# A change to a kernel

A Trainium2 kernel in Tile for eight cores. Each change is traced through the code before it is run; then its result is given, and at the end why.

## The inputs

From the reference program:

~~~python
D_MODEL = 1024
BATCH = 1
SEQ = 1024
DEPTH = 2
CHUNK = 64
N_A_LAYERS = DEPTH // 2
N_B_LAYERS = DEPTH - N_A_LAYERS
A_HEADS = 8
A_HEAD_K = 128
A_HEAD_V = 128
A_QK_WIDTH = A_HEADS * A_HEAD_K
A_V_WIDTH = A_HEADS * A_HEAD_V
A_CONV = 4
A_CONV_WIDTH = 2 * A_QK_WIDTH + A_V_WIDTH
A_IN_WIDTH = 2 * A_QK_WIDTH + 2 * A_V_WIDTH + 2 * A_HEADS
B_HEADS = 16
B_HEAD_DIM = 64
B_WIDTH = B_HEADS * B_HEAD_DIM
LEFT_CHUNKS = 8
BAND = (LEFT_CHUNKS + 1) * CHUNK
REL_CLIP = 256
FFN_DIM = 2816
FFN_CONV = 3
EPS = 1e-6
NEG_INF = -1e30
kernel_name = "yoco_gdn_chunkattn_convffn"
_drawn_inputs = setup_float32
def setup_float32(seed: int = 0) -> dict:
    key = jax.random.key(0)
    ks = jax.random.split(key, 22)
    def nrm(k, shape, scale):
        return jax.random.normal(k, shape, jnp.float32) * scale
    dt = jnp.exp(jax.random.uniform(ks[5], (N_A_LAYERS, A_HEADS), jnp.float32,
                                    minval=math.log(1e-3), maxval=math.log(1e-1)))
    return {
        "x": nrm(ks[0], (BATCH, SEQ, D_MODEL), 1.0),
        "a_norm": 1.0 + nrm(ks[1], (N_A_LAYERS, D_MODEL), 0.02),
        "a_w_in": nrm(ks[2], (N_A_LAYERS, D_MODEL, A_IN_WIDTH), D_MODEL ** -0.5),
        "a_conv": nrm(ks[3], (N_A_LAYERS, A_CONV, A_CONV_WIDTH), A_CONV ** -0.5),
        "a_A_log": jnp.log(jax.random.uniform(ks[4], (N_A_LAYERS, A_HEADS), jnp.float32, minval=1.0, maxval=16.0)),
        "a_dt_bias": dt + jnp.log(-jnp.expm1(-dt)),
        "a_out_norm": 1.0 + nrm(ks[6], (N_A_LAYERS, A_HEAD_V), 0.02),
        "a_w_out": nrm(ks[7], (N_A_LAYERS, A_V_WIDTH, D_MODEL), A_V_WIDTH ** -0.5),
        "kv_norm": 1.0 + nrm(ks[8], (D_MODEL,), 0.02),
        "w_kv": nrm(ks[9], (D_MODEL, 2 * B_WIDTH), D_MODEL ** -0.5),
        "b_norm": 1.0 + nrm(ks[10], (N_B_LAYERS, D_MODEL), 0.02),
        "b_w_q": nrm(ks[11], (N_B_LAYERS, D_MODEL, B_WIDTH), D_MODEL ** -0.5),
        "b_rel_bias": nrm(ks[12], (N_B_LAYERS, B_HEADS, 2 * REL_CLIP + 1), 0.1),
        "b_w_out": nrm(ks[13], (N_B_LAYERS, B_WIDTH, D_MODEL), B_WIDTH ** -0.5),
        "f_norm": 1.0 + nrm(ks[14], (DEPTH, D_MODEL), 0.02),
        "f_w_up": nrm(ks[15], (DEPTH, D_MODEL, 2 * FFN_DIM), D_MODEL ** -0.5),
        "f_conv": nrm(ks[16], (DEPTH, FFN_CONV, 2 * FFN_DIM), FFN_CONV ** -0.5),
        "f_conv_b": nrm(ks[17], (DEPTH, 2 * FFN_DIM), 0.01),
        "f_w_down": nrm(ks[18], (DEPTH, FFN_DIM, D_MODEL), FFN_DIM ** -0.5),
        "final_norm": 1.0 + nrm(ks[19], (D_MODEL,), 0.02),
    }
def setup_float32(seed=0):
    import zlib
    import numpy as np
    out = dict(_drawn_inputs(seed))
    spreads = {}
    factors = {'a_out_norm': 4.458,
     'kv_norm': 8.0,
     'b_norm': 8.0,
     'b_rel_bias': 7.741,
     'f_norm': 2.961,
     'f_conv_b': 6.054,
     'final_norm': 2.838}
    for name, (base, spread) in spreads.items():
        noise = np.random.default_rng([zlib.crc32(name.encode()), seed]).standard_normal(out[name].shape)
        drawn = base * np.exp(spread * noise) if base else spread * noise
        out[name] = __import__('jax').numpy.asarray(drawn.astype(out[name].dtype))
    for name, factor in factors.items():
        out[name] = (out[name] * factor).astype(out[name].dtype)
    return out
def setup_inputs():
    return {k: jnp.asarray(v).astype(jnp.bfloat16) for k, v in setup_float32(0).items()}
~~~

## The kernel

This version passes the check below. Parts that the changes do not touch are left out, as marked.

~~~python
import math
import numpy as np
import concourse.bass as bass
from concourse import mybir
F16 = mybir.dt.float16
F32 = mybir.dt.float32
BF = mybir.dt.bfloat16
I32 = mybir.dt.int32
A = mybir.ActivationFunctionType
O = mybir.AluOpType
AX = mybir.AxisListType
G8 = [list(range(8))]
EPS = 1e-6
# ... lines 14 to 22 left out
def _consts():
    j = np.arange(128)[:, None]
    i = np.arange(128)[None, :]
    ident = (j == i).astype(np.float16)
# ... lines 27 to 37 left out
    ones = np.ones((128, 128), np.float16)
    c16 = np.concatenate([ident] + lv + [ms, mi, sel.reshape(128, 1024), ones], axis=1)
    tri = (j <= i).astype(np.float32)
    c32 = np.concatenate([tri, np.ones((128, 128), np.float32)], axis=1)
    return c16, c32
def run(*gens):
    for g in gens:
        for _ in g:
            pass
def take(g, n):
    for _ in range(n):
        if next(g, 0) is not None:
            return
def mix(a, b, na=1, nb=1):
    end = object()
    la = lb = True
    while la or lb:
        for _ in range(na if la else 0):
            if next(a, end) is end:
                la = False
                break
        for _ in range(nb if lb else 0):
            if next(b, end) is end:
                lb = False
                break
def drive(a, b, na=1, nb=1):
    end = object()
    while True:
        for _ in range(na):
            if next(a, end) is end:
                return
        for _ in range(nb):
            next(b, end)
def mix2(a, b):
    live = [a, b]
    while live:
        for g in list(live):
            try:
                next(g)
# ... lines 77 to 82 stand in the diff
def chain(*gens):
    for g in gens:
        yield from g
class K:
    def __init__(self, tc, ins, outs):
        self.tc, self.nc, self.ins, self.out = tc, tc.nc, ins, outs[0]
    def bc(self, ap, shape):
        return ap.to_broadcast(shape)
# ... lines 91 to 100 stand in the diff
        V.tensor_scalar(y[:].bitcast(I32), x.bitcast(I32), -0.5, 1597463007.0, op0=O.mult, op1=O.add)
        V.tensor_scalar(xh[:], x, -0.5, None, op0=O.mult)
# ... lines 103 to 109 stand in the diff
        y = pool.tile(shape, F32, name="lny", tag=tag + "y")
        e = pool.tile(shape, F32, name="lne", tag=tag + "e")
        d = pool.tile(shape, F32, name="lnd", tag=tag + "d")
        V.tensor_scalar(y[:], x.bitcast(I32), math.log(2) * 2.0**-23, -(127 - 0.043) * math.log(2), op0=O.mult, op1=O.add)
        self.nc.scalar.activation(e[:], y[:], A.Exp)
        yield
        V.tensor_tensor(d[:], x, e[:], op=O.subtract)
        V.tensor_tensor(e[:], x, e[:], op=O.add)
        V.reciprocal(e[:], e[:])
        V.tensor_tensor(d[:], d[:], e[:], op=O.mult)
        V.scalar_tensor_tensor(y[:], d[:], 2.0, y[:], op0=O.mult, op1=O.add)
        return y
# ... lines 122 to 128 stand in the diff
        yield
        ps = self.px()([128, 64], F32)
        for k in range(8):
            nc.tensor.matmul(ps[:], self.ones[:], sq[:, k, :], start=(k == 0), stop=(k == 7))
# ... lines 133 to 139 stand in the diff
        n = len(ktiles)
        for m in range(8):
            for i, (wi, si) in enumerate(ktiles):
                nc.tensor.matmul(ps[:, m, :], wi(m), si, start=(i == 0), stop=(i == n - 1))
# ... lines 144 to 157 stand in the diff
        self.exchange(xg, hn, h, repeat="R p k f -> S p k R f")
        self.xg[h] = xg
        yield
    def ffn_up(self, l, h):
        nc, xg = self.nc, self.xg[h]
        V, S, T = nc.vector, nc.scalar, nc.tensor
# ... lines 164 to 166 left out
        for t in range(3):
            m = 128 if t < 2 else 96
            for gv in range(2):
                ut = gv * 3 + t
                ps = self.pm.tile([128, 512], F32, name="mm")
                c0 = gv * 352 + t * 128
                for k in range(8):
                    T.matmul(ps[:m], wu[:, k, c0 : c0 + m], xg[:, k, :, :], start=(k == 0), stop=(k == 7))
# ... lines 175 to 179 left out
                S.activation(u[:m, 2:514], ps[:m], A.Copy)
                y = self.fw.tile([128, 512], F32, name="fy%d" % gv)
                S.activation(y[:m], ps[:m], A.Identity, bias=cw[:m, ut, 3:4], scale=cw[:m, ut, 2:3])
                if h == 0:
                    V.tensor_copy(halo[:m], u[:m, 512:514])
                V.scalar_tensor_tensor(y[:m], u[:m, 1:513], cw[:m, ut, 1:2], y[:m], op0=O.mult, op1=O.add)
                if gv == 0:
                    V.scalar_tensor_tensor(y[:m], u[:m, 0:512], cw[:m, ut, 0:1], y[:m], op0=O.mult, op1=O.add)
                    yg = y
                else:
                    s = self.fw.tile([128, 512], F16, name="fs", bufs=2)
                    S.activation(s[:m], yg[:m], A.Silu)
                    yv = self.fw.tile([128, 512], F16, name="fv", bufs=2)
                    V.scalar_tensor_tensor(yv[:m], u[:m, 0:512], cw[:m, ut, 0:1], y[:m], op0=O.mult, op1=O.add)
# ... lines 194 to 196 left out
        self.exchange(ag, a, h, rearrange="R p t (S f) -> S p R t f")
        self.fag[h] = ag
        yield
    def ffn_down(self, l, h):
        wd, ag = self.wd[l], self.fag[h]
        kt = []
        for R in range(8):
            for t in range(3):
                kk = 128 if t < 2 else 96
                kt.append((lambda m, R=R, t=t, kk=kk: wd[:kk, R, t, m * 128 : m * 128 + 128], ag[:kk, R, t, :]))
        yield from self.proj_residual(h, kt, 1)
    def load_up(self, l, pool):
        nc, ins, pid = self.nc, self.ins, self.pid
        wu = self.wu[l] = pool.tile([128, 8, 704], BF, name="wu%d" % l)
        src = ins["f_w_up"][l].rearrange("(k p) c -> p k c", p=128)
        return [(wu[:, :, gv * 352 : gv * 352 + 352], src[:, :, bass.ds(pid * 352 + gv * 2816, 352)], wu[:, 0, gv * 352 : gv * 352 + 1]) for gv in range(2)]
    def load_ffn_consts(self, l):
        nc, ins, pid = self.nc, self.ins, self.pid
        g = self.fg[l] = self.cst.tile([128, 8], BF, name="fg%d" % l)
        nc.sync.dma_start(out=g[:], in_=ins["f_norm"][l].rearrange("(k p) -> p k", p=128))
        cwb = self.cwb[l] = self.cst.tile([128, 6, 4], BF, name="cwb%d" % l)
        nc.vector.memset(cwb[:], 0.0)
        for gv in range(2):
            base = gv * 2816
            for t in range(3):
                m = 128 if t < 2 else 96
                sl = bass.ds(pid * 352 + (base + t * 128), m)
                nc.sync.dma_start(out=cwb[:m, gv * 3 + t, 0:3], in_=ins["f_conv"][l][:, sl].rearrange("a p -> p a"))
                nc.sync.dma_start(out=cwb[:m, gv * 3 + t, 3:4], in_=ins["f_conv_b"][l][sl].unsqueeze(1))
        self.cw[l] = self.cst.tile([128, 6, 4], F32, name="cw%d" % l)
        u = self.u[l] = self.cst.tile([128, 6, 2], F16, name="halo%d" % l)
        nc.vector.memset(u[:], 0.0)
    def ffn_consts(self, l):
        self.nc.vector.tensor_copy(self.cw[l][:], self.cwb[l][:])
    def load_down(self, l, pool):
        ins = self.ins
        wd = self.wd[l] = pool.tile([128, 8, 3, 1024], BF, name="wd")
        ps = []
        for R in range(8):
            ps.append((wd[:, R, 0:2, :], ins["f_w_down"][l][R * 352 : R * 352 + 256, :].rearrange("(t p) d -> p t d", p=128), wd[:, R, 0, 0:1]))
        ws = ins["f_w_down"][l].rearrange("(r q) d -> q r d", q=352)
        for R in (0, 4):
            ps.append((wd[:96, R : R + 4, 2, :], ws[256:352, R : R + 4], wd[:96, R, 2, 0:1]))
        return ps
    def load_attn_out(self):
        w = self.wo2 = self.wp.tile([128, 8, 1024], BF, name="wo")
        src = self.ins["b_w_out"][0]
        return [(w[:, R : R + 2, :], src[R * 128 : R * 128 + 256, :].rearrange("(r p) d -> p r d", p=128), w[:, R, 0:1]) for R in (0, 2, 4, 6)]
    def now(self, pieces):
        for o, i, _ in pieces:
# ... lines 247 to 252 left out
    def load_a(self, t16, C16, t32, C32):
# ... lines 254 to 256 left out
        xo = self.xo = self.xp.tile([128, 1024], BF, name="xo", bufs=1)
        for h in range(2):
            D(out=xo[h * 64 : h * 64 + 64, :], in_=x2[bass.ds(pid * 64 + h * 512, 64), :])
        D(out=C16[:, 0:128], in_=t16[:, 0:128])
        g = self.ag = cst.tile([128, 8], BF, name="ag")
        D(out=g[:], in_=ins["a_norm"][0].rearrange("(k p) -> p k", p=128))
        D(out=C16[:, 2304:2432], in_=t16[:, 2304:2432])
        raw = self.w16 = self.xp.tile([128, 8, 514], BF, name="w16", bufs=1)
        src = ins["a_w_in"][0].rearrange("(k p) c -> p k c", p=128)
        def w(ty):
            D(out=raw[:, :, ty * 128 : ty * 128 + 128], in_=src[:, :, bass.ds(pid * 128 + ty * 1024, 128)])
        w(1)
        cwb = self.acw = cst.tile([128, 3, 4], BF, name="acw")
        for ty in (1, 0, 2):
            D(out=cwb[:, ty, :], in_=ins["a_conv"][0][:, bass.ds(pid * 128 + ty * 1024, 128)].rearrange("t p -> p t"))
        w(0)
        for s in range(2):
            D(out=raw[:, :, 512 + s : 513 + s], in_=src[:, :, bass.ds(pid + (4096 + 8 * s), 1)])
        sb = self.asb = cst.tile([128, 2], BF, name="asb")
        D(out=sb[:, 0:1], in_=ins["a_A_log"][:].to_broadcast([128, 1]))
        D(out=sb[:, 1:2], in_=ins["a_dt_bias"][:].to_broadcast([128, 1]))
        D(out=C32[:], in_=t32[:])
        ty = [(raw[:, :, t * 128 : t * 128 + 128], src[:, :, bass.ds(pid * 128 + t * 1024, 128)], raw[:, 0, t * 128 : t * 128 + 1]) for t in (2, 3)]
        self.later = ty + [(C16[:, 128:2304], t16[:, 128:2304], C16[:, 128:129])]
        self.dg = cst.tile([128, 3, 4, 128], F16, name="dg")
        onw = self.onwb = cst.tile([128, 1], BF, name="onw")
        D(out=onw[:], in_=ins["a_out_norm"][0].unsqueeze(1))
        self.onw = cst.tile([128, 1], F32, name="onwf")
    def prep_consts(self):
        nc, cst, sb = self.nc, self.cst, self.asb
        self.nA = cst.tile([128, 1], F32, name="nA")
        nc.scalar.activation(self.nA[:], sb[:, 0:1], A.Exp)
# ... lines 289 to 291 left out
    def fold_conv(self, ty, E):
        for t in range(4):
            if E is self.nc.scalar:
                E.activation(self.dg[:, ty, t, :], self.ident[:], A.Copy, scale=self.acw32[:, ty, t : t + 1])
            else:
                E.tensor_scalar(self.dg[:, ty, t, :], self.ident[:], self.acw32[:, ty, t : t + 1], None, op0=O.mult)
    def own_x(self):
        nc = self.nc
        V, S, T = nc.vector, nc.scalar, nc.tensor
# ... lines 301 to 308 left out
        pn = self.pm.tile([128, 8, 128], F16, name="mm")
# ... lines 310 to 316 left out
        for h in range(2):
            xg = self.xg[h] = self.xgp.tile([128, 8, 8, 64], F16, name="xg")
            self.exchange(xg, hn[h], h, repeat="R p k f -> S p k R f")
        pt = self.pt.tile([128, 8, 128], BF, name="tp")
# ... lines 321 to 324 left out
    def fill(self, ps, n):
        for _ in range(n):
            self.nc.tensor.matmul(ps, self.ident[:], self.ident[:], start=True, stop=True)
    def warm(self, src, n):
        ps = self.pm.tile([128, 512], F32, name="mm")
        for _ in range(n):
            self.nc.tensor.matmul(ps[:], self.identb[:], src, start=True, stop=True)
    def in_proj(self, h, tys):
        nc = self.nc
        V, S, T = nc.vector, nc.scalar, nc.tensor
# ... lines 335 to 339 left out
        ps = {}
        for ty in tys:
            if ty == 4:
                ba = self.pg.tile([128, 4, 2], F32, name="pg")
# ... lines 344 to 348 left out
                V.tensor_scalar(v2[:, 1, :], ba[:, :, 1], self.dt[:], None, op0=O.add)
                yield
            elif ty < 4:
                p = ps[ty] = self.pm.tile([128, 512], F32, name="mm")
# ... lines 353 to 356 left out
                if ty == 3:
                    th = self.wk.tile([128, 512], F32, name="th", bufs=1)
                    S.activation(th[:], p[:], A.Tanh, scale=0.5)
                    yield
                    V.scalar_tensor_tensor(self.zs[h][:], th[:], 1.0, p[:], op0=O.add, op1=O.mult)
                else:
                    u = self.ua[:, ty, :]
                    if h == 1:
                        S.activation(u[:, 0:3], u[:, 512:515], A.Copy)
                    if ty == 1:
                        V.tensor_copy(u[:, 3:515], p[:])
                    else:
                        S.activation(u[:, 3:515], p[:], A.Copy)
                    yield
            else:
# ... lines 372 to 379 left out
                S.activation(th[:], pc[:], A.Tanh)
                yield
                dst = self.vs[h][:] if ty == 2 else self.kq[h][:, :, 1 - ty, :]
                V.scalar_tensor_tensor(
                    dst, th[:].rearrange("p (n c) -> p n c", n=4), 1.0, pc[:].rearrange("p (n c) -> p n c", n=4), op0=O.add, op1=O.mult
                )
        yield
    def prep(self, h):
        nc, wk, gp = self.nc, self.wk, self.gp
        V, S, T = nc.vector, nc.scalar, nc.tensor
        v2, kq = self.v2[h], self.kq[h]
        sq = gp.tile([128, 4, 2, 128], F16, name="kqsq", bufs=1)
        V.tensor_tensor(sq[:], kq[:], kq[:], op=O.mult)
        x = wk.tile([128, 4, 4], F32, name="lnx")
        ab = wk.tile([128, 2, 4], F32, name="ab")
        S.activation(ab[:], v2[:], A.Abs)
        S.activation(ab[:], ab[:], A.Exp, scale=-1.0)
        V.tensor_scalar(x[:, 0:2, :], ab[:], 1.0, None, op0=O.add)
        yield
        sc = self.pt.tile([128, 4, 2], F32, name="tp")
        for n in range(4):
            for s in range(2):
                T.matmul(sc[:, n, s : s + 1], sq[:, n, s, :], self.ones[:, 0:1], start=True, stop=True)
        V.tensor_scalar(x[:, 2:4, :], sc[:].rearrange("p n s -> p s n"), EPS, None, op0=O.add)
        L = yield from self.ln(wk, x[:], [128, 4, 4], "ll")
        sp = wk.tile([128, 2, 4], F32, name="sp")
        V.scalar_tensor_tensor(sp[:], v2[:], 0.0, L[:, 0:2, :], op0=O.max, op1=O.add)
# ... lines 407 to 409 left out
        gc = self.pt.tile([128, 8], F32, name="tp")
# ... lines 411 to 414 left out
        V.scalar_tensor_tensor(ai[:], L[:, 2:4, :], -0.5, gc[:, 0:4].unsqueeze(1).to_broadcast([128, 2, 4]), op0=O.mult, op1=O.add)
# ... lines 416 to 419 left out
        V.tensor_scalar(ai[:, 1, :], ai[:, 1, :], -0.5 * math.log(128.0), None, op0=O.add)
        hl = wk.tile([128, 2, 2, 4], F16, name="hl")
        V.tensor_copy(hl[:, :, 0, :], ai[:])
        V.tensor_tensor(pk[:, 2, :], pk[:, 3, :], bj[:], op=O.add)
# ... lines 424 to 426 left out
        S.activation(pk[:], pk[:], A.Exp)
        yield
        prt = self.pt.tile([16, 128], F16, name="tp")
        T.transpose(prt[:], hl[:].rearrange("p a b c -> p (a b c)"), self.ident[:])
# ... lines 431 to 434 left out
    def prep_m(self, h):
        nc, wk, gp = self.nc, self.wk, self.gp
        V, S, T = nc.vector, nc.scalar, nc.tensor
        kq, vs, bj, rt, pk = self.kq[h], self.vs[h], self.bj[h], self.rt[h], self.pk[h]
        ptk = self.pt.tile([128, 4, 128], F16, name="tp")
        for n in range(4):
            T.transpose(ptk[:, n, :], kq[:, n, 0, :], self.ident[:])
        ptv = self.pt.tile([128, 4, 128], F16, name="tp")
        for n in range(4):
            T.transpose(ptv[:, n, :], vs[:, n, :], self.ident[:])
        yield
        W = gp.tile([128, 4, 3, 128], F16, name="Wma", bufs=2)
        Kb = gp.tile([128, 4, 128], F16, name="Kb", bufs=2)
        bv = gp.tile([128, 4, 128], F16, name="bv", bufs=2)
        qd = gp.tile([128, 4, 128], F16, name="qd", bufs=2)
        self.W[h], self.Kb[h], self.bv[h], self.qd[h] = W, Kb, bv, qd
        for n in range(4):
            db = self.pg.tile([128, 384], F32, name="pg")
            T.matmul(db[:, 256:384], self.sel[0:16, 4 + n, :], rt[:], start=True, stop=True)
            T.matmul(db[:, 0:256], self.ident[:], self.mneg[:], start=True, stop=False)
            T.matmul(db[:, 0:128], self.sel[0:16, n, :], rt[:], start=False, stop=False)
            T.matmul(db[:, 128:256], self.sel[0:16, 4 + n, :], rt[:], start=False, stop=True)
            dx = wk.tile([128, 256], F32, name="dx", bufs=2)
            S.activation(dx[:], db[:, 0:256], A.Exp, bias=bj[:, n : n + 1])
            e = wk.tile([128, 128], F16, name="eq", bufs=3)
            S.activation(e[:], db[:, 256:384], A.Exp)
            pk2 = self.pg.tile([128, 256], F32, name="pg")
            T.matmul(pk2[:], kq[:, n, 0, :], kq[:, n, :, :].rearrange("p a c -> p (a c)"), start=True, stop=True)
            V.tensor_tensor(W[:, n, 0:2, :].rearrange("p a c -> p (a c)"), pk2[:], dx[:], op=O.mult)
            V.tensor_tensor(qd[:, n, :], kq[:, n, 1, :], e[:], op=O.mult)
            V.tensor_scalar(Kb[:, n, :], ptk[:, n, :], pk[:, 0, n : n + 1], None, op0=O.mult)
            V.tensor_scalar(W[:, n, 2, :], ptk[:, n, :], pk[:, 2, n : n + 1], None, op0=O.mult)
            S.activation(bv[:, n, :], ptv[:, n, :], A.Copy, scale=pk[:, 1, n : n + 1])
            yield
    def gdn_inv(self, h):
        nc, wk, gp = self.nc, self.wk, self.gp
        V, S, T = nc.vector, nc.scalar, nc.tensor
        W = self.W[h]
        sh = [128, 4, 128]
        idb = self.ident[:].unsqueeze(1).to_broadcast(sh)
        TA = self.TA[h] = gp.tile(sh, F16, name="TA", bufs=2)
        TB = gp.tile(sh, F16, name="TB", bufs=2)
        ct = {}
        def mask(l):
            c = ct[l] = gp.tile(sh, F16, name="ct%d" % h, bufs=3)
            E = nc.gpsimd if l > 2 else V
            E.tensor_tensor(c[:], W[:, :, 0, :], self.lvl[:, l, :].unsqueeze(1).to_broadcast(sh), op=O.mult)
        mask(0)
# ... lines 483 to 489 stand in the diff
                V.tensor_tensor(TA[:], idb, py[:], op=O.subtract)
                V.tensor_tensor(TB[:], idb, ct[0][:], op=O.subtract)
                mask(2)
                mask(3)
                yield
                continue
            ys = gp.tile(sh, F16, name="ys", bufs=2)
            S.activation(ys[:], py[:], A.Copy, scale=-1.0)
            if 3 < l + 3 < 7:
# ... lines 499 to 505 stand in the diff
            if l < 6:
                pb = self.pm.tile(sh, F32, name="mm")
                for n in range(4):
                    T.matmul(pb[:, n, :], self.ident[:], TB[:, n, :], start=True, stop=False)
                    T.matmul(pb[:, n, :], ys[:, n, :], TB[:, n, :], start=False, stop=True)
                S.activation(TB[:], pb[:], A.Copy)
            yield
    def gdn_gh(self, h):
        nc, wk, gp = self.nc, self.wk, self.gp
        V, S, T = nc.vector, nc.scalar, nc.tensor
        W, TA = self.W[h], self.TA[h]
        GH = gp.tile([128, 4, 2, 128], F16, name="GH", bufs=2)
        Q2 = gp.tile([128, 4, 128], F16, name="Q2", bufs=2)
        AT = gp.tile([128, 4, 128], F16, name="AT", bufs=2)
        self.GH[h], self.Q2[h], self.AT[h] = GH, Q2, AT
        p1 = {}
        def first(n):
            p1[n] = self.pg.tile([128, 256], F32, name="pg")
            T.matmul(p1[n][:], TA[:, n, :], W[:, n, 1:3, :].rearrange("p a c -> p (a c)"), start=True, stop=True)
        first(0)
        first(1)
        for n in range(4):
            S.activation(GH[:, n, :, :], p1[n][:].rearrange("p (a c) -> p a c", a=2), A.Copy)
            yield
            p2 = self.pg.tile([128, 256], F32, name="pg")
            self.fill(p2[:, 0:128], 2)
            T.matmul(p2[:], self.Kb[h][:, n, :], GH[:, n, :, :].rearrange("p a c -> p (a c)"), start=True, stop=True)
            if n < 2:
                first(n + 2)
            V.scalar_tensor_tensor(AT[:, n, :], self.ident[:], self.pk[h][:, 3, n : n + 1], p2[:, 128:256], op0=O.mult, op1=O.subtract)
            V.tensor_tensor(Q2[:, n, :], self.qd[h][:, n, :], p2[:, 0:128], op=O.subtract)
    def gdn_scan(self, h):
        nc, wk, gp = self.nc, self.wk, self.gp
        V, S, T = nc.vector, nc.scalar, nc.tensor
        GH, bv = self.GH[h], self.bv[h]
        po = self.pt.tile([128, 4, 128], F32, name="tp")
        ps = {}
        def first(n):
            ps[n] = self.pg.tile([128, 128], F32, name="pg")
            T.matmul(ps[n][:], GH[:, n, 1, :], bv[:, n, :], start=True, stop=(h == 0 and n == 0))
        first(0)
        for n in range(4):
            zero = h == 0 and n == 0
            if not zero:
                T.matmul(ps[n][:], self.AT[h][:, n, :], self.S[:], start=False, stop=True)
            if n < 3:
                first(n + 1)
            T.matmul(po[:, n, :], bv[:, n, :], GH[:, n, 0, :], start=True, stop=zero)
            if not zero:
                T.matmul(po[:, n, :], self.S[:], self.Q2[h][:, n, :], start=False, stop=True)
            if not (h == 1 and n == 3):
                s = gp.tile([128, 128], F16, name="S", bufs=2)
                V.tensor_copy(s[:], ps[n][:])
                self.S = s
            yield
        self.po[h] = po
    def gdn_out(self, h):
        nc, wk, gp = self.nc, self.wk, self.gp
        V, S, T = nc.vector, nc.scalar, nc.tensor
        po = self.po[h]
        if h == 0:
            V.tensor_scalar(self.onw[:], self.onwb[:], 0.5, None, op0=O.mult)
        sq = wk.tile([128, 512], BF, name="osq", bufs=1)
        pof = po[:].rearrange("p n c -> p (n c)")
        S.activation(sq[:], pof, A.Square)
        t = wk.tile([128, 512], F32, name="ot", bufs=1)
# ... lines 572 to 588 stand in the diff
        self.send_heads(h)
        yield
    def send_heads(self, h):
        self.oa[h] = self.wk.tile([128, 8, 64], F16, name="oa")
        self.exchange(self.oa[h], self.og[h], h, rearrange="R p (S f) -> S p R f")
    def out_proj(self, h, w):
        oa = self.oa[h]
        yield from self.proj_residual(h, [(lambda m, R=R: w[:, R, m * 128 : m * 128 + 128], oa[:, R, :]) for R in range(8)], 4)
    def load_attn(self):
        nc, ins, pid, cst = self.nc, self.ins, self.pid, self.cst
        raw = w = self.wp.tile([128, 8, 384], F16, name="wqkv")
        src = ins["w_kv"][:].rearrange("(k p) c -> p k c", p=128)
        nc.gpsimd.dma_start(out=raw[:, :, 0:128], in_=ins["b_w_q"][0].rearrange("(k p) c -> p k c", p=128))
        nc.gpsimd.dma_start(out=raw[:, :, 128:256], in_=src[:, :, bass.ds(pid * 128, 128)])
        nc.gpsimd.dma_start(out=raw[:, :, 256:384], in_=src[:, :, bass.ds(pid * 128 + 1024, 128)])
        g = cst.tile([128, 2, 8], BF, name="bg")
# ... lines 605 to 608 left out
        ext = nc.dram_tensor("relext", [2, 640], BF)
        nc.sync.dma_start(out=ext[:, 0:320], in_=rb[:, 193:513])
        nc.sync.dma_start(out=ext[:, 320:640], in_=rb[:, 512:513].to_broadcast([2, 320]))
        brev = cst.tile([128, 576], BF, name="brev")
        for hh in range(2):
            nc.sync.dma_start(out=brev[hh * 64 : hh * 64 + 64, :], in_=bass.AP(ext, hh * 640, [[1, 64], [1, 576]]))
        self.brev = brev
    def fold_attn(self):
        w, g, P = self.wqkv, self.bg, self.nc.gpsimd
        P.tensor_scalar(g[:, 0, :], g[:, 0, :], 0.125, None, op0=O.mult)
        for i in range(3):
            wi = w[:, :, i * 128 : i * 128 + 128]
            P.tensor_tensor(wi, wi, g[:, min(i, 1), :].unsqueeze(2).to_broadcast([128, 8, 128]), op=O.mult)
    def attn_bias(self):
        self.bias = self.cst.tile([128, 576], BF, name="bias")
        self.nc.vector.tensor_scalar(self.bias[:], self.brev[:, ::-1], -1.0, None, op0=O.mult)
    def attn_bufs(self):
# ... lines 626 to 630 left out
        self.pnb = [[self.bp.tile([128, 640], F16, name="pn%d%d" % (i, j)) for j in range(2)] for i in range(2)]
# ... lines 632 to 634 left out
    def attn_proj(self, h):
        nc, xg = self.nc, self.xg[h]
        V, S, T = nc.vector, nc.scalar, nc.tensor
        w = self.wqkv
        for ty in (1, 0):
            ps = self.pm.tile([128, 512], F32, name="mm")
            for k in range(8):
                T.matmul(ps[:], w[:, k, ty * 128 : ty * 128 + 128], xg[:, k, :, :], start=(k == 0), stop=(k == 7))
                if k % 2 and k < 7:
                    yield
            if ty == 1:
                S.activation(self.kT[:, h * 512 : h * 512 + 512], ps[:], A.Copy)
            else:
                for hh in range(2):
                    r = slice(hh * 64, hh * 64 + 64)
                    dst = self.qbd[r, h * 8 : h * 8 + 8, hh * 64 : hh * 64 + 64]
                    src = ps[r].rearrange("p (n c) -> p n c", n=8)
                    if hh:
                        V.tensor_scalar(dst, src, -1.0, None, op0=O.mult)
                    else:
                        S.activation(dst, src, A.Copy, scale=-1.0)
            yield
        ps = self.pm.tile([128, 4, 128], F32, name="mm")
        for n in range(4):
            for k in range(8):
                T.matmul(ps[:, n, :], xg[:, k, 2 * n : 2 * n + 2, :].rearrange("p r f -> p (r f)"), w[:, k, 256:384], start=(k == 0), stop=(k == 7))
            if n < 3:
                yield
        V.tensor_copy(self.vv[:, h * 4 : h * 4 + 4, :], ps[:])
        yield
    def attn(self, h):
        nc, wk = self.nc, self.bp
        V, S, T = nc.vector, nc.scalar, nc.tensor
        oT = self.og[h] = wk.tile([128, 512], F16, name="og", bufs=2)
        st = {}
        def scores(i):
            n = h * 8 + i
# ... lines 672 to 677 stand in the diff
            st[i] = (n, lo, Wd, pss)
        def soft(i):
            n, lo, Wd, pss = st[i]
            s = wk.tile([128, 576], F32, name="as", bufs=2)
            mx = wk.tile([128, 1], F32, name="amx", bufs=3)
            V.tensor_tensor_reduce(s[:, :Wd], pss[:, :Wd], self.bias[:, 576 - Wd : 576], 1.0, 3.0e38, O.add, O.min, mx[:])
            p = wk.tile([128, 576], F16, name="ap", bufs=3)
            sm = wk.tile([128, 1], F32, name="asm", bufs=3)
            S.activation(p[:, :Wd], s[:, :Wd], A.Exp, scale=-1.0, bias=mx[:], accum_out=sm[:])
            st[i] = (n, lo, Wd, p, sm)
        def probs(i):
            n, lo, Wd, p, sm = st[i]
            V.reciprocal(sm[:], sm[:])
            pn = self.pnb[n % 2][(n // 2) % 2]
            p0 = (lo % 2) * 64
            V.tensor_scalar(pn[:, p0 : p0 + Wd], p[:, :Wd], sm[:], None, op0=O.mult)
            if n in (9, 11):
                V.memset(pn[:, 0:64], 0.0)
            if n % 2 == 0 and n < 8:
                V.memset(pn[:, Wd : Wd + 64], 0.0)
        def turn(i):
            n, lo = st[i][:2]
            nb = n // 2 + 1 - lo // 2
            pn = self.pnb[n % 2][(n // 2) % 2]
            pt = self.pt.tile([128, 5, 128], F16, name="tp")
            ptS = wk.tile([128, 5, 128], F16, name="ptS", bufs=3)
            for b in range(nb):
                T.transpose(pt[:, b, :], pn[:, b * 128 : b * 128 + 128], self.ident[:])
            S.activation(ptS[:, 0:nb, :], pt[:, 0:nb, :], A.Copy)
# ... lines 707 to 721 left out
                    V.tensor_copy(oT[r, c0 : c0 + 256].rearrange("p (n c) -> p n c", n=4), po[r, :, hh * 64 : hh * 64 + 64])
        scores(0)
        for t in range(11):
            if 0 <= t - 2 < 8:
                turn(t - 2)
            if t + 1 < 8:
# ... lines 728 to 733 stand in the diff
                probs(t - 1)
            if 0 <= t - 3 < 8:
                evac(t - 3)
            if t == 10:
                self.send_heads(h)
            yield
# ... lines 740 to 760 stand in the diff
        tc, nc, ins = self.tc, self.nc, self.ins
        self.pid = nc.partition_id()
        self.wu, self.cw, self.wd, self.u, self.fg, self.cwb = {}, {}, {}, {}, {}, {}
        self.kq, self.vs, self.zs, self.sc, self.ba, self.ct, self.og, self.xg, self.fag = ({} for _ in range(9))
        self.xn, self.rx, self.rb, self.bj, self.rt, self.rstd, self.TA, self.oa, self.v2, self.xss, self.sp, self.gc = ({} for _ in range(12))
        self.W, self.Kb, self.bv, self.qd, self.pk, self.GH, self.Q2, self.AT, self.po = ({} for _ in range(9))
        with ExitStack() as es:
            P = lambda n, b: es.enter_context(tc.sbuf_pool(name=n, bufs=b, side="left"))
            PS = lambda n, b: es.enter_context(tc.psum_pool(name=n, bufs=b))
            R = lambda n, b: tc.sbuf_pool(name=n, bufs=b, side="right", reuse_waits="tile")
            self.cst, self.wp, self.wdp, self.wk = P("cst", 1), P("wp", 1), P("wdp", 1), P("wk", 2)
            self.pm, self.pt = PS("pm", 2), PS("pt", 2)
# ... lines 773 to 776 left out
            C16 = cst.tile([128, c16.shape[1]], F16, name="C16")
            C32 = cst.tile([128, 256], F32, name="C32")
            self.ident = C16[:, 0:128]
# ... lines 780 to 782 left out
            self.ones = C16[:, 2304:2432]
            self.tri, self.ones32 = C32[:, 0:128], C32[:, 128:256]
            self.identb = cst.tile([128, 128], BF, name="identb")
            self.eps = cst.tile([128, 1], F32, name="eps")
            nc.vector.memset(self.eps[:], EPS)
            self.hres = [cst.tile([128, 8, 64], F32, name="hres%d" % h) for h in range(2)]
            self.fng = cst.tile([128, 8], BF, name="fng")
            E = mybir.EngineType
            es.enter_context(tc.manual_schedule(engines={E.PE, E.Activation, E.DVE, E.Pool, E.SP}))
            PF = lambda n, b: es.enter_context(tc.sbuf_pool(name=n, bufs=b, side="left", reuse_waits="tile"))
            self.use_mm = False
            self.xgp = PF("xgp", 2)
            with tc.psum_pool(name="pg", bufs=4) as self.pg, R("gp", 2) as self.gp:
                with R("xp", 2) as xp:
# ... lines 797 to 801 left out
                    V.tensor_copy(self.identb[:], self.ident[:])
                    self.acw32 = cst.tile([128, 3, 4], F32, name="acw32")
                    S.activation(self.eps[:], self.eps[:], A.Square)
                    self.own_x()
                    V.tensor_scalar(self.acw32[:], self.acw[:], 0.5, None, op0=O.mult)
                    run(self.paced(self.later[:2]))
# ... lines 808 to 810 left out
                    wo = self.wp.tile([128, 8, 1024], BF, name="wo")
                    self.load_attn()
                    lo = self.load_down(0, self.wdp)
                    src = ins["a_w_out"][0].rearrange("(r p) d -> p r d", p=128)
                    lo = [(wo[:, r : r + 2, :], src[:, r : r + 2, :], wo[:, r, 0:1]) for r in (0, 2, 4, 6)] + self.load_up(0, self.wp) + lo
                    ld = self.paced(lo)
                    self.fold_attn()
                    self.warm(self.xo[:, 0:512], 16)
                    pj = self.in_proj(0, (1, 0, 4, 11, 10))
# ... lines 820 to 869 stand in the diff
~~~

## The check

Each version is built for the chip and then run in the instruction-level simulator with its race detector on. The run must end, and the outputs must be finite and agree with the reference within bounds. A version can fail by a data race, a semaphore race, a deadlock, NaN or inf, wrong values, a read of memory that it has not written, or a refusal by the build. The simulator fills memory that was never written with NaN and refuses most reads of bytes that still belong to an earlier tile. Tile gives a tile its slot at its first write; tiles of one tag take their slots in the order in which the code first writes them, while other ready work may be reordered; a deadlock over slots is found when the kernel is built. The race detector takes semaphore waits and drains, with what follows from them, as order. Queue order serves between TensorE's matmuls and transposes, except in the row-tile case below; on another engine it does not order a compute instruction's write after an earlier compute instruction's read, whatever the distance. It also counts as data races, when nothing orders them, two engines on one PSUM bank and 32-partition quadrant, reads included; two matmuls from different row tiles of one tiling mode into one bank and quadrant; and two Pool instructions in which different Q7 cores both read or both write the same 16 partitions, the cores being counted from each operand's start partition. A wait on an engine's compute instruction covers its earlier compute instructions. Most reads of SBUF or PSUM bytes last written under another tensor's name are refused, padding included.

## Change 1, to the kernel above

~~~diff
--- before.py
+++ after.py
@@ -77,6 +77,10 @@
                 yield
             except StopIteration:
                 live.remove(g)
+def slow(g, k):
+    for _ in g:
+        for _ in range(k + 1):
+            yield
 def idle(n):
     for _ in range(n):
         yield
@@ -91,10 +95,10 @@
     def exchange(self, out_t, in_t, h, **kw):
         with self.tc.collective(replica_groups=G8, shared_outs=[out_t[:]], sems=1, stream="half%d" % h) as cc:
             (r,) = cc.sems
-            inc = cc.remote_dma_broadcast_einops(out_t[:], in_t[:], remote_sem=r, **kw)
+            inc = cc.remote_dma_broadcast_einops(out_t[:], in_t[:] if not isinstance(in_t, bass.AP) else in_t, remote_sem=r, **kw)
             cc.wait_inc(r, inc, acquire=[out_t[:]])
-    def rsqrt(self, pool, x, shape, tag):
-        V = self.nc.vector
+    def rsqrt(self, pool, x, shape, tag, V=None):
+        V = V or self.nc.vector
         y = pool.tile(shape, F32, name="rsy", tag=tag + "y")
         xh = pool.tile(shape, F32, name="rsxh", tag=tag + "xh")
         u = pool.tile(shape, F32, name="rsu", tag=tag + "u")
@@ -103,7 +107,11 @@
         for _ in range(2):
             V.tensor_tensor(u[:], y[:], y[:], op=O.mult)
             V.tensor_tensor(u[:], u[:], xh[:], op=O.mult)
-            V.scalar_tensor_tensor(y[:], u[:], 1.5, y[:], op0=O.add, op1=O.mult)
+            if V is self.nc.vector:
+                V.scalar_tensor_tensor(y[:], u[:], 1.5, y[:], op0=O.add, op1=O.mult)
+            else:
+                V.tensor_scalar(u[:], u[:], 1.5, None, op0=O.add)
+                V.tensor_tensor(y[:], u[:], y[:], op=O.mult)
         return y
     def ln(self, pool, x, shape, tag):
         V = self.nc.vector
@@ -122,7 +130,7 @@
     def px(self):
         pool, name = (self.pm, "mm") if self.use_mm else (self.pt, "tp")
         return lambda shape, dt: pool.tile(shape, dt, name=name)
-    def norm(self, h):
+    def norm(self, h, E=None):
         nc = self.nc
         sq = self.wk.tile([128, 8, 64], BF, name="nsq", bufs=1)
         nc.scalar.activation(sq[:], self.hres[h][:], A.Square)
@@ -133,7 +141,10 @@
         yield
         var = self.wk.tile([128, 64], F32, name="nvar")
         nc.vector.tensor_scalar(var[:], ps[:], 1.0 / 1024, EPS, op0=O.mult, op1=O.add)
-        self.rstd[h] = self.rsqrt(self.wk, var[:], [128, 64], "n")
+        self.rstd[h] = self.rsqrt(self.wk, var[:], [128, 64], "n", E)
+        if E is not None:
+            yield
+            yield
     def proj_residual(self, h, ktiles, step=2):
         nc = self.nc
         ps = self.px()([128, 8, 64], F32)
@@ -144,14 +155,14 @@
             if m % step == step - 1:
                 yield
         nc.vector.tensor_tensor(self.hres[h][:], self.hres[h][:], ps[:], op=O.add)
-    def allgather_norm(self, h, gain=None):
+    def allgather_norm(self, h, gain=None, E=None):
         nc = self.nc
         hsrc = self.hres[h]
         if gain is not None:
             hg = self.wk.tile([128, 8, 64], F32, name="hg", bufs=1)
-            nc.vector.tensor_tensor(hg[:], hsrc[:], gain[:].unsqueeze(2).to_broadcast([128, 8, 64]), op=O.mult)
+            (E or nc.vector).tensor_tensor(hg[:], hsrc[:], gain[:].unsqueeze(2).to_broadcast([128, 8, 64]), op=O.mult)
             hsrc = hg
-        yield from self.norm(h)
+        yield from self.norm(h, E)
         hn = self.wk.tile([128, 8, 64], F16, name="hn")
         nc.vector.tensor_tensor(hn[:], hsrc[:], self.rstd[h][:].unsqueeze(1).to_broadcast([128, 8, 64]), op=O.mult)
         xg = self.xgp.tile([128, 8, 8, 64], F16, name="xg")
@@ -483,7 +494,6 @@
         mask(1)
         for l in range(7):
             py = self.pg.tile(sh, F32, name="pg")
-            self.fill(py[:, 0, :], 3)
             for n in range(4):
                 T.matmul(py[:, n, :], ct[l][:, n, :], self.ident[:] if l == 0 else TA[:, n, :], start=True, stop=True)
             if l == 0:
@@ -499,7 +509,6 @@
                 mask(l + 3)
             yield
             pa = self.pg.tile(sh, F32, name="pg")
-            self.fill(pa[:, 0, :], 3)
             for n in range(4):
                 T.matmul(pa[:, n, :], TB[:, n, :], ys[:, n, :], start=True, stop=True)
             V.tensor_tensor(TA[:], TA[:], pa[:], op=O.add)
@@ -572,17 +581,21 @@
         V.scalar_tensor_tensor(t[:], pof, self.onw[:], self.zs[h][:], op0=O.mult, op1=O.mult)
         yield
         pn = self.pg.tile([128, 512], F32, name="pg")
+        if h:
+            self.fill(pn[:, 0:128], 8)
         for n in range(4):
             T.matmul(pn[:, n : n + 1], sq[:, n * 128 : n * 128 + 128], self.ones[:, 0:1], start=True, stop=True)
         va = wk.tile([128, 4], F32, name="ova")
         V.tensor_scalar(va[:], pn[:, 0:4], 1.0 / 128, EPS, op0=O.mult, op1=O.add)
         r = self.rsqrt(wk, va[:], [128, 4], "o")
-        dgr = wk.tile([128, 4, 128], F16, name="odg", bufs=1)
+        r16 = wk.tile([128, 4], F16, name="or16")
+        V.tensor_copy(r16[:], r[:])
+        yield
+        pr = self.pg.tile([128, 512], F32, name="pg")
+        if h:
+            self.fill(pr[:, 0:128], 24)
         for n in range(4):
-            V.tensor_scalar(dgr[:, n, :], self.ident[:], r[:, n : n + 1], None, op0=O.mult)
-        yield
-        pr = self.pg.tile([128, 512], F32, name="pg")
-        T.matmul(pr[:], self.ones[:], dgr[:].rearrange("p n c -> p (n c)"), start=True, stop=True)
+            T.matmul(pr[:, n * 128 : n * 128 + 128], r16[:, n : n + 1].to_broadcast([128, 128]), self.ident[:], start=True, stop=True)
         og = gp.tile([128, 512], F16, name="og", bufs=2)
         V.tensor_tensor(og[:], t[:], pr[:], op=O.mult)
         self.og[h] = og
@@ -672,6 +685,8 @@
             lo = max(0, n - 8)
             Wd = (n + 1 - lo) * 64
             pss = self.pz.tile([128, 640], F32, name="pz")
+            if h == 1:
+                self.fill(pss[:, 0:128], 4)
             T.matmul(pss[:, 0 : min(512, Wd)], self.qbd[:, n, :], self.kT[:, lo * 64 : lo * 64 + min(512, Wd)], start=True, stop=True)
             if Wd > 512:
                 T.matmul(pss[:, 512:Wd], self.qbd[:, n, :], self.kT[:, lo * 64 + 512 : lo * 64 + Wd], start=True, stop=True)
@@ -728,6 +743,8 @@
                 scores(t + 1)
             if 0 <= t - 3 < 8:
                 values(t - 3)
+            if h == 1 and t >= 7:
+                self.fill(self.pz.tile([128, 640], F32, name="pz")[:, 0:128], 10)
             if t < 8:
                 soft(t)
             if 0 <= t - 1 < 8:
@@ -740,21 +757,36 @@
     def final(self, h):
         nc, wk = self.nc, self.bp
         V, S, T = nc.vector, nc.scalar, nc.tensor
-        yield from self.norm(h)
-        y = self.rstd[h]
-        t = wk.tile([128, 8, 64], F32, name="ft")
-        V.tensor_tensor(t[:], self.hres[h][:], y[:].unsqueeze(1).to_broadcast([128, 8, 64]), op=O.mult)
-        yb = wk.tile([128, 8, 64], BF, name="fyb")
-        V.tensor_tensor(yb[:], t[:], self.fng[:].unsqueeze(2).to_broadcast([128, 8, 64]), op=O.mult)
-        pt = self.pt.tile([64, 8, 128], BF, name="tp")
+        hg = wk.tile([128, 8, 64], F16, name="ft", bufs=2)
+        V.tensor_tensor(hg[:], self.hres[h][:], self.fng[:].unsqueeze(2).to_broadcast([128, 8, 64]), op=O.mult)
+        sq = self.wk.tile([128, 8, 64], BF, name="nsq", bufs=1)
+        S.activation(sq[:], self.hres[h][:], A.Square)
+        yield
+        pt = [self.pz.tile([64, 4, 128], F16, name="pz") for _ in range(2)]
         for k in range(8):
-            T.transpose(pt[:, k, :], yb[:, k, :], self.identb[:])
-        yo = wk.tile([64, 1024], BF, name="fyo", bufs=2)
-        V.tensor_copy(yo[:], pt[:].rearrange("p k c -> p (k c)"))
-        yield
-        ya = self.wp.tile([64, 8, 1024], BF, name="wo")
-        self.exchange(ya, yo, h, repeat="R p d -> S p R d")
-        nc.sync.dma_start(out=self.out[0, h * 512 : h * 512 + 512, :].rearrange("(r p) d -> p r d", p=64), in_=ya[:])
+            T.transpose(pt[k // 4][:, k % 4, :], hg[:, k, :], self.ident[:])
+        ps = self.pt.tile([64, 1], F32, name="tp")
+        for k in range(8):
+            T.matmul(ps[:], sq[:, k, :], self.ones[:, 0:1], start=(k == 0), stop=(k == 7))
+        yield
+        va = wk.tile([64, 1], F32, name="fva")
+        V.tensor_scalar(va[:], ps[:], 1.0 / 1024, EPS, op0=O.mult, op1=O.add)
+        r = self.rsqrt(wk, va[:], [64, 1], "f")
+        yo = wk.tile([64, 2, 512], BF, name="fyo", bufs=2)
+        V.tensor_scalar(yo[:, 0, :], pt[0][:].rearrange("p k c -> p (k c)"), r[:], None, op0=O.mult)
+        S.activation(yo[:, 1, :], pt[1][:].rearrange("p k c -> p (k c)"), A.Copy, scale=r[:])
+        yield
+        rows = self.out[0, h * 512 : h * 512 + 512, :].rearrange("(r p) d -> p r d", p=64)
+        if h == 0:
+            ya = self.wp.tile([64, 8, 1024], BF, name="wo")
+            self.exchange(ya, yo, h, repeat="R p j d -> S p R (j d)")
+            nc.sync.dma_start(out=rows, in_=ya[:])
+        else:
+            ya = [self.xgp.tile([64, 8, 512], BF, name="xg") for _ in range(2)]
+            for j in range(2):
+                self.exchange(ya[j], yo[:, j, :], 1 - j, repeat="R p d -> S p R d")
+            for j in range(2):
+                nc.sync.dma_start(out=rows[:, :, j * 512 : j * 512 + 512], in_=ya[j][:])
         yield
     def main(self):
         from contextlib import ExitStack
@@ -820,50 +852,64 @@
                     take(pj, 5)
                     run(self.paced(self.later[2:]))
                     run(pj)
-                    h0 = chain(self.prep(0), self.prep_m(0), self.gdn_inv(0), self.gdn_gh(0), self.gdn_scan(0), self.gdn_out(0))
-                    proj = chain(self.in_proj(0, (2, 3, 12)), self.in_proj(1, (1, 0, 4, 11, 10)))
+                    pr = chain(self.prep(0), self.prep_m(0))
                     take(ld, 2)
-                    drive(proj, mix2(h0, ld), 2, 2)
+                    drive(chain(self.in_proj(0, (2, 3, 12)), self.in_proj(1, (1, 0, 4, 11, 10))), mix2(pr, ld), 2, 2)
+                    run(pr)
+                    h0 = chain(self.gdn_inv(0), self.gdn_gh(0), self.gdn_scan(0), self.gdn_out(0))
                     h1 = self.prep(1)
-                    drive(self.in_proj(1, (2, 3, 12)), mix2(mix2(h0, h1), ld), 1, 1)
+                    run(ld)
+                    drive(self.in_proj(1, (2, 3, 12)), mix2(h1, h0), 1, 1)
+                    self.load_ffn_consts(0)
+                    self.load_ffn_consts(1)
                 self.fw, self.fa = PF("fw", 2), PF("fa", 2)
-                h1 = chain(h1, self.prep_m(1), self.gdn_inv(1), self.gdn_gh(1), self.gdn_scan(1))
-                drive(h0, mix2(h1, ld), 1, 1)
-                run(ld)
-                self.load_ffn_consts(0)
-                self.load_ffn_consts(1)
-                take(h1, 4)
+                pr = chain(h1, self.prep_m(1))
+                drive(pr, h0, 2, 1)
+                h1 = chain(self.gdn_inv(1), self.gdn_gh(1), self.gdn_scan(1), self.gdn_out(1))
+                drive(h0, h1, 1, 1)
+                take(h1, 2)
                 self.use_mm = True
                 drive(chain(self.out_proj(0, wo), self.allgather_norm(0, self.fg[0])), h1)
                 self.use_mm = False
+                run(h1)
                 self.ffn_consts(0)
                 self.ffn_consts(1)
                 self.attn_bias()
                 up = self.ffn_up(0, 0)
-                run(h1)
-                drive(self.gdn_out(1), up, 1, 3)
                 take(up, 4)
-                run(self.out_proj(1, wo), self.allgather_norm(1, self.fg[0]))
+                run(self.out_proj(1, wo))
+                drive(self.allgather_norm(1, self.fg[0]), up, 1, 2)
             with R("bp", 1) as self.bp, tc.psum_pool(name="pz", bufs=2) as self.pz:
                 self.attn_bufs()
                 nc.sync.dma_start(out=self.fng[:], in_=ins["final_norm"][:].rearrange("(k p) -> p k", p=128))
                 ld = self.paced(self.load_attn_out() + self.load_up(1, self.bp))
                 mix(chain(up, self.ffn_up(0, 1)), ld, 6, 1)
-                run(self.ffn_down(0, 0), self.allgather_norm(0))
-                run(self.ffn_down(0, 1), self.allgather_norm(1))
+                run(self.ffn_down(0, 0))
+                dn = self.ffn_down(0, 1)
+                drive(self.allgather_norm(0), dn, 1, 1)
+                run(dn)
+                pj = self.attn_proj(0)
+                drive(self.allgather_norm(1), pj, 1, 2)
+                run(pj)
                 ld = self.paced(self.load_down(1, self.wdp))
-                run(self.attn_proj(0))
-                mix(self.attn(0), mix2(self.attn_proj(1), chain(idle(3), ld)), 1, 2)
+                ld = chain(idle(3), slow(ld, 3))
+                pj = self.attn_proj(1)
+                drive(self.attn(0), mix2(pj, ld), 1, 2)
+                run(pj)
                 at = self.attn(1)
                 take(at, 3)
+                at = mix2(at, ld)
                 drive(at, chain(self.out_proj(0, self.wo2), self.allgather_norm(0, self.fg[1])))
-                up = self.ffn_up(1, 0)
-                take(up, 10)
-                run(self.out_proj(1, self.wo2), self.allgather_norm(1, self.fg[1]))
+                up = mix2(self.ffn_up(1, 0), ld)
+                take(up, 8)
+                run(self.out_proj(1, self.wo2))
+                drive(self.allgather_norm(1, self.fg[1]), up, 1, 2)
                 run(up)
                 run(self.ffn_up(1, 1))
                 run(self.ffn_down(1, 0))
-                mix(self.ffn_down(1, 1), self.final(0), 2, 1)
+                dn, fin = self.ffn_down(1, 1), self.final(0)
+                drive(fin, dn, 1, 2)
+                run(dn)
                 run(self.final(1))
 def kernel(tc, ins, outs):
     K(tc, ins, outs).main()
~~~

### Trace

1. Hunks in order.
- `slow`: new generator, no instructions.
- `exchange`: accepts an AP as input.
- `rsqrt`, `norm`, `allgather_norm`: optional engine argument.
- `gdn_inv`: two `fill` calls on "pg" tiles removed.
- `gdn_out`: fills on `pn`/`pr`; `dgr` replaced by `r16` [128,4] F16 and four broadcast matmuls.
- `attn`: fills in "pz" when h is 1.
- `final`: rewritten; tags "ft", "nsq", "pz", "tp", "fva", "fy"/"fxh"/"fu", "fyo", "wo", "xg".
- `main`: new interleavings; `load_ffn_consts` moved into the `xp` block.

2. Engine argument: does any caller pass `E`? Every `allgather_norm` call in `main` gives at most `self.fg[...]`, and `final` calls `rsqrt` with four arguments. Hence `V = V or self.nc.vector` is the vector engine and the same fused instruction is emitted. The gpsimd branch stays dead.

3. Removed fills: `py` and `pa` are next written by `start=True` matmuls over each `[:, n, :]`, so all 512 columns are defined before the reads. No semaphore went with the fills.

4. `gdn_out` values. Before: ones^T @ (ident * r), giving pr[m, n*128+c] = r[c, n]. Now the stationary operand is `r16[:, n:n+1].to_broadcast([128, 128])` and ident is moving: out[m, c] = sum over p of r16[p, n]*ident[p, c] = r16[c, n]. The same numbers, with r rounded to F16 in both. A zero column step lies within the range the Trainium skill gives for fast weight loading (-1023 to 1024). All fills precede the real matmuls on one PE queue, in the same tile; each real matmul has start=True on disjoint columns, and clearing bits leaves data. `r16` is written by `V.tensor_copy` before use, and 1024 bytes of "odg" disappear.

5. `attn` fills. For h=1, Wd is 576, so the 0:512 matmul rewrites columns 0:128 after the fill. For the loose tiles at t=7..10: scores(0..7) use slots 0,1,...,1; the t=7 tile takes slot 0 from scores(6), read by `soft(6)` at t=6. The t=8 tile can take slot 1, read by `soft(7)` at t=7, already emitted. The t=9 and t=10 tiles follow fills nobody reads. Each of these slot waits points backward in code.

6. Slots in the first GDN part. Could `po` of `gdn_scan(0)` be taken while `prep_m(1)` holds both "tp" slots as `ptk` and `ptv`? That would be a build deadlock. `gdn_inv` yields 1 + 6*2 = 13 times and `gdn_gh` 4, so scan starts on the 18th step of h0. In `drive(self.in_proj(1, (2, 3, 12)), mix2(h1, h0), 1, 1)`, h1 and h0 share the steps. `in_proj`'s inner yields are left out. With about four per projection the drive has about 11 steps, so h0 gets about 5. In `drive(pr, h0, 2, 1)`, `prep_m(1)` yields five times, with about nothing left of `prep(1)`, for about 2 h0 steps. h0 stands near 8, short of 18; the count rests partly on unseen yields.

7. `drive(h0, h1, 1, 1)`: "pg" has four slots. Taking slots in the order of first writes: p1_0, p1_1, X, p2_0, p1_2, X', p2_1, p1_3, X'', with X from `gdn_inv(1)`. X' can take p1_1's slot: the GH copy of n=1 stands just before it. X'' can take p1_2's slot, just read at n=2. Later, X and p2 are consumed in their own step. "ys" with two buffers: one per head, read on that head's next step, before that head's next allocation. "ot" and "osq" have one buffer, but h0 leads h1 through `gdn_out`. With `use_mm`, `proj_residual` holds one "mm" slot and `pb`, if still running, the other within a step.

8. `mix2(pr, ld)` dropped and `pr` continued by `run(pr)`: closing the wrapper leaves the inner generators alive. `run(ld)` finishes the weights before use. `load_ffn_consts` fills unique `cst` tiles, and `ffn_consts` comes later. Whether `paced` adds anything is left out.

9. Second part. `drive(self.allgather_norm(0), dn, 1, 1)`: `dn` holds one "tp", norm's `ps` the other. `attn_proj(0)` starts after `xg[0]` is set. `load_down(1)` reuses "wd" after `run(dn)`. The tail `at = mix2(at, ld)` ends only when both end, so all pieces of `wd[1]` are issued before `ffn_down(1, 0)`. Does the chained `out_proj(0)` plus `allgather_norm(0)` finish in that drive? It has roughly six steps (2 + 2 + 1, plus an end) against at least eight of `at`, so `xg[0]` exists for `ffn_up(1, 0)`.

10. `final`. `hg` is F16: residuals times about 2.8 are of order tens, far from overflow. Each transpose gives [64,128] F16, unit step and even runs, eight of them over two "pz" tiles; V reads pt[0] and S reads pt[1], different banks. `ps[:]` sums squares per token in [64,1], accumulated over k with start only at k=0; its "tp" slot is beside `dn`'s. `r` is a [64,1] F32 scalar, legal as `scale` on Copy, and per token, the row partition after the transpose. The product equals hres*fng*rstd. "ft" grows to 2*1024 bytes from 2048, and "fyb" goes.

11. Exchanges for h=1: `ya` tiles are 8*512*2 = 8192 bytes, the size of xg (8*8*64*2). Their slots held the `xg` tiles of layer 1's ffn, last read by `ffn_up(1, 0)` and `ffn_up(1, 1)`, both run out earlier. Streams are "half1" for j=0 and "half0" for j=1, each with its own collective and `sems=1`; a slot now changes stream. Could a peer write early? The collective declares `shared_outs=[out_t[:]]` and `wait_inc(..., acquire=[out_t[:]])` per tile, so slot release is tied to the tile, not the stream. The output DMA reads what those waits acquire. For h=0 the pattern "R p j d -> S p R (j d)" joins two contiguous axes, 2*512 = 1024, as `ya` [64,8,1024] needs. "wo" was last read in `out_proj(1, self.wo2)`.

12. Weighing: no printed line fails. The riskiest new accesses are the two final exchanges into "xg" slots, closed by `shared_outs`/`acquire` on each tile after `run(self.ffn_up(1, 1))`. Next is "tp" in step 6, where hidden yield counts would need to double. The forecast is that it passes.

Verdict before the run: it passes the check (chance of passing: 79 in 100).

### Result

The version passed the check.

## Why change 1 passed

A near version read memory that it had not written, or went out of bounds:

~~~text
concourse.bass_interp.WorkerFailure: Worker process crashed during simulation: 1 (exit code 1), 2 (exit code 1), 3 (exit code 1), 4 (exit code 1), 5 (exit code 1), 6 (exit code 1), 7 (exit code 1), 8 (exit code 1)
Worker 1 raised RuntimeError: Attempt to read data for sbuf tensor vv_1632 (id: 202) accessed memory that's potentially conflicting with
- zs_457 (line 350, id: 64)
~~~

From that version to this one:

~~~diff
--- before.py
+++ after.py
@@ -894,9 +894,11 @@
                 ld = self.paced(self.load_down(1, self.wdp))
                 ld = chain(idle(3), slow(ld, 3))
-                drive(self.attn(0), mix2(self.attn_proj(1), ld), 1, 2)
+                pj = self.attn_proj(1)
+                drive(self.attn(0), mix2(pj, ld), 1, 2)
+                run(pj)
                 at = self.attn(1)
                 take(at, 3)
                 at = mix2(at, ld)
-                drive(at, chain(self.out_proj(0, self.wo2), self.allgather_norm(0, self.fg[1], nc.gpsimd)))
+                drive(at, chain(self.out_proj(0, self.wo2), self.allgather_norm(0, self.fg[1])))
                 up = mix2(self.ffn_up(1, 0), ld)
                 take(up, 8)
~~~

The risk sits in `drive(self.attn(0), mix2(pj, ld), 1, 2)`, because `drive` returns when its first generator ends and drops the rest of the second.

`attn(0)` yields 11 times. Each trip takes two steps of `mix2`, which alternate between `pj` and `ld`, as long as `chain(idle(3), slow(ld, 3))` still has steps; two yields of `paced` over its ten pieces are enough for that, and though the lines of `paced` are left out, the near version's message agrees. So `pj` gets 11 steps. `attn_proj(1)` yields 4 times for each of `(1, 0)`, then 3 times between the `n` groups. Its `V.tensor_copy(self.vv[:, h * 4 : h * 4 + 4, :], ps[:])` is therefore emitted only on step 12.

`run(pj)` performs that step before `attn(1)` starts, so the second half of `vv` is written first.

The near version passed an anonymous `self.attn_proj(1)`, which nothing could finish. Its message names `vv_1632` over bytes of `zs_457`, which fits the missing copy. It also passed `nc.gpsimd` to one norm; that argument does not touch `vv`. The read in `attn` is left out, so the message supplies the reader's tensor.

The old `mix` ran both generators to their ends. The generator count comes from the code, and the refusal to read another tile's bytes from the message. The passing run settles this for the simulator only.

On a chip. No chip run of this version is shown, and a pass in the simulator leaves that open.

The trace in hindsight. The pass was forecast, but the nearest danger was not examined. Step 9 checks the neighbouring drives and skips `drive(self.attn(0), mix2(pj, ld), 1, 2)`, where 11 steps fall one short of the 12 needed and `run(pj)` closes the gap.

Step 10 is false in ""ft" grows to 2*1024 bytes from 2048": 8*64*4 is 2048 before and 2*8*64*2 is 2048 after, so it is unchanged.

Steps 6 and 7 rest on estimated yields of `in_proj` and `prep`, whose lines are partly left out; step 8 leaves `paced` open. The result settles the "tp" and "pg" slot doubts and the last exchanges into "xg" slots for this build and simulator run.

To carry over. Where a change replaces a loop that exhausts both generators with one that stops at the end of the first, count the steps given to the second and check that a later call runs its remaining writes before their first reader.
